# A change to a kernel

A Trainium2 kernel in Tile. Each change is traced through the code before it is run; then its result is given, and at the end why.

## The inputs

From the reference program:

~~~python
D_MODEL = 1024
BATCH = 1
SEQ = 1024
DEPTH = 1
HEAD_DIM = 64
MLA_HEADS = 8
MLA_Q_RANK = 256
MLA_KV_RANK = 128
MLA_NOPE_DIM = 64
MLA_ROPE_DIM = 32
MLA_V_DIM = HEAD_DIM
ROPE_THETA = 10000.0
DIL_HEADS = 8
DIL_PAIRS = ((128, 1), (512, 4), (2048, 16))
DIL_BLOCK = 128
DIL_WIDTH = DIL_HEADS * HEAD_DIM
MLA_WIDTH = MLA_HEADS * MLA_V_DIM
MIX_WIDTH = MLA_WIDTH + DIL_WIDTH
IN_SPLITS = (MLA_Q_RANK, MLA_KV_RANK, MLA_ROPE_DIM, DIL_WIDTH, DIL_WIDTH, DIL_WIDTH)
IN_WIDTH = sum(IN_SPLITS)
D_FF = 2816
CONV_WIDTH = 3
Q_BLOCK = 128
DN_ALPHA = (2.0 * DEPTH) ** 0.25
DN_BETA = (8.0 * DEPTH) ** -0.25
LN_EPS = 1e-5
RMS_EPS = 1e-6
kernel_name = "hybrid_mla_dilated_swa_convffn_deepnorm"
_drawn_inputs = setup_inputs
def setup_inputs(seed: int = 0) -> dict:
    key = jax.random.key(seed)
    ks = jax.random.split(key, 17)
    f32 = jnp.float32
    x = jax.random.normal(ks[0], (BATCH, SEQ, D_MODEL), f32)
    col_scale = jnp.concatenate([jnp.ones((IN_WIDTH - DIL_WIDTH,), f32),
                                 jnp.full((DIL_WIDTH,), DN_BETA, f32)])
    w_in = jax.random.normal(ks[1], (D_MODEL, IN_WIDTH), f32) * D_MODEL ** -0.5 * col_scale
    g_cq = 1.0 + 0.02 * jax.random.normal(ks[2], (MLA_Q_RANK,), f32)
    g_ckv = 1.0 + 0.02 * jax.random.normal(ks[3], (MLA_KV_RANK,), f32)
    w_uq = jax.random.normal(ks[4], (MLA_Q_RANK, MLA_HEADS, MLA_NOPE_DIM + MLA_ROPE_DIM), f32) * MLA_Q_RANK ** -0.5
    w_uk = jax.random.normal(ks[5], (MLA_KV_RANK, MLA_HEADS, MLA_NOPE_DIM), f32) * MLA_KV_RANK ** -0.5
    w_uv = jax.random.normal(ks[6], (MLA_KV_RANK, MLA_HEADS, MLA_V_DIM), f32) * MLA_KV_RANK ** -0.5 * DN_BETA
    w_o = jax.random.normal(ks[7], (MIX_WIDTH, D_MODEL), f32) * MIX_WIDTH ** -0.5 * DN_BETA
    ln1_g = 1.0 + 0.02 * jax.random.normal(ks[8], (D_MODEL,), f32)
    ln1_b = 0.02 * jax.random.normal(ks[9], (D_MODEL,), f32)
    w_up = jax.random.normal(ks[10], (D_MODEL, 2 * D_FF), f32) * D_MODEL ** -0.5 * DN_BETA
    conv_w = jax.random.normal(ks[11], (CONV_WIDTH, 2 * D_FF), f32) * CONV_WIDTH ** -0.5
    conv_b = 0.01 * jax.random.normal(ks[12], (2 * D_FF,), f32)
    w_down = jax.random.normal(ks[13], (D_FF, D_MODEL), f32) * D_FF ** -0.5 * DN_BETA
    ln2_g = 1.0 + 0.02 * jax.random.normal(ks[14], (D_MODEL,), f32)
    ln2_b = 0.02 * jax.random.normal(ks[15], (D_MODEL,), f32)
    return {"x": x, "w_in": w_in, "g_cq": g_cq, "g_ckv": g_ckv, "w_uq": w_uq,
            "w_uk": w_uk, "w_uv": w_uv, "w_o": w_o, "ln1_g": ln1_g, "ln1_b": ln1_b,
            "w_up": w_up, "conv_w": conv_w, "conv_b": conv_b, "w_down": w_down,
            "ln2_g": ln2_g, "ln2_b": ln2_b}
def setup_inputs(seed=0):
    import zlib
    import numpy as np
    out = dict(_drawn_inputs(seed))
    spreads = {}
    factors = {'g_cq': 8.0,
     'g_ckv': 8.0,
     'ln1_g': 8.418,
     'ln1_b': 8.096,
     'conv_b': 27.479,
     'ln2_g': 23.723,
     'ln2_b': 23.681}
    for name, (base, spread) in spreads.items():
        noise = np.random.default_rng([zlib.crc32(name.encode()), seed]).standard_normal(out[name].shape)
        drawn = base * np.exp(spread * noise) if base else spread * noise
        out[name] = __import__('jax').numpy.asarray(drawn.astype(out[name].dtype))
    for name, factor in factors.items():
        out[name] = (out[name] * factor).astype(out[name].dtype)
    return out
~~~

## The kernel

This version passes the check below.

~~~python
import math
from itertools import islice
from contextlib import ExitStack
import numpy as np
import concourse.bass as bass
from concourse import mybir
F32 = mybir.dt.float32
I32 = mybir.dt.int32
F32R = mybir.dt.float32r
AF = mybir.ActivationFunctionType
ALU = mybir.AluOpType
S = 1024
DM = 1024
NT = S // 128
KT = DM // 128
FF = 2816
NF = FF // 128
HEADS = 8
ALPHA = 2.0 ** 0.25
LN_EPS = 1e-5
RMS_EPS = 1e-6
NEG = -1.0e30
def layer_kernel(tc, xT, xn, wqk, wv, wc, gc, wuq, wuk, wuv, wo, lnv, wup, cw, wdn,
                 ident_d, dtab_d, mask_d, cse_d, cso_d, krt_d, out):
    nc = tc.nc
    ctx = ExitStack()
    with ctx:
        ec = ctx.enter_context
        const = ec(tc.tile_pool(name="const", bufs=1))
        k4 = ec(tc.tile_pool(name="k4", bufs=34))
        rot = ec(tc.tile_pool(name="rot", bufs=2))
        small = ec(tc.tile_pool(name="small", bufs=5))
        ps = ec(tc.tile_pool(name="ps", bufs=1, space=bass.MemoryType.PSUM))
        dram = ec(tc.tile_pool(name="dram", bufs=1, space=bass.MemoryType.DRAM))
        def big(name, shape=(128, 1024), dt=F32):
            return k4.tile(list(shape), dt, tag="k4", name=name)
        def raw(name, shape=(128, 1024)):
            return rot.tile(list(shape), F32, tag="raw", bufs=2, name=name)
        region = {}
        def stage(name):
            if region:
                region["cm"].__exit__(None, None, None)
            region["cm"] = tc.tile_pool(name=name, bufs=2)
            region["pool"] = region["cm"].__enter__()
        def rt(name, tag, bufs=2, shape=(128, 1024), dt=F32):
            return region["pool"].tile(list(shape), dt, tag=tag, bufs=bufs, name=name)
        def tt(name):
            return rt(name, "T")
        def wt_tile(name, shape, dt=F32R):
            return rot.tile(list(shape), dt, tag="w", bufs=4, name=name)
        def quart(name, tag, shape=(128, 256)):
            return small.tile(list(shape), F32, tag=tag, bufs=2, name=name)
        def half(name, tag):
            return rt(name, tag, 2, (128, 512), F32R)
        def pS(name):
            return ps.tile([128, 1024], F32, tag="S", bufs=2, name=name)
        def pT(name):
            return ps.tile([128, 512], F32, tag="T", bufs=2, name=name)
        def pO(name):
            return ps.tile([128, 512], F32, tag="O", bufs=1, name=name)
        def pM(name):
            return ps.tile([128, 512], F32, tag="M", bufs=1, name=name)
        def split(hi, lo, src, eng=nc.vector):
            nc.scalar.activation(hi, src, AF.Copy)
            eng.tensor_tensor(lo, src, hi.bitcast(F32), op=ALU.subtract)
        def load_split(name, src, shape, alloc=wt_tile, eng=nc.vector):
            r = raw(name + "_r", shape)
            nc.sync.dma_start(r, src)
            hi = alloc(name + "_h", shape, dt=F32R)
            lo = alloc(name + "_l", shape, dt=F32R)
            split(hi, lo, r, eng)
            return hi, lo
        def load_pair(name, src):
            r = raw(name + "_r", (128, 512))
            nc.sync.dma_start(r, src)
            t = big(name, (128, 2, 512), F32R)
            split(t[:, 0], t[:, 1], r)
            return t[:, 0], t[:, 1]
        def mm3(acc, a, b, first, last):
            nc.tensor.matmul(acc, a[0], b[0], start=first, stop=False)
            nc.tensor.matmul(acc, a[0], b[1], start=False, stop=False)
            nc.tensor.matmul(acc, a[1], b[0], start=False, stop=last)
        def rsqrt(out, v, n, eps):
            x = small.tile([128, n], F32, tag="rx", bufs=2, name="rx")
            y = small.tile([128, n], F32, tag="ry", bufs=2, name="ry")
            t = small.tile([128, n], F32, tag="rt", bufs=2, name="rt")
            nc.vector.tensor_scalar(x, v, eps, None, op0=ALU.add)
            yi = y.bitcast(I32)
            nc.vector.tensor_scalar(yi, x.bitcast(I32), 1, None, op0=ALU.logical_shift_right)
            nc.vector.tensor_scalar(yi, yi, -1.0, float(0x5F3759DF), op0=ALU.mult, op1=ALU.add)
            nc.vector.tensor_scalar(x, x, -0.5, None, op0=ALU.mult)
            for i in range(3):
                if n == 1:
                    nc.vector.tensor_scalar(t, x, y, y, op0=ALU.mult, op1=ALU.mult)
                    nc.vector.tensor_scalar(out if i == 2 else y, t, 1.5, y, op0=ALU.add, op1=ALU.mult)
                    continue
                nc.vector.tensor_tensor(t, y, y, op=ALU.mult)
                nc.vector.tensor_tensor(t, t, x, op=ALU.mult)
                nc.vector.scalar_tensor_tensor(out if i == 2 else y, t, 1.5, y, op0=ALU.add, op1=ALU.mult)
        ident = const.tile([128, 128], F32, name="ident")
        ones = const.tile([128, 128], F32, name="ones")
        gcs = const.tile([128, 3], F32, name="gcs")
        cws = const.tile([128, 2 * NF, 4], F32, name="cws")
        def load_constants():
            nc.sync.dma_start(ident, ident_d)
            nc.gpsimd.memset(ones, 1.0)
            nc.sync.dma_start(gcs, gc)
            nc.sync.dma_start(cws, cw)
        oT = [[dram.tile([8, 128, 256], F32, name=f"oT{k}{j}") for j in range(4)] for k in range(2)]
        vmd = [dram.tile([128, NT, 128], F32, name=f"vmd{i}") for i in range(4)]
        pd = [dram.tile([128, DM], F32, name=f"pd{t}") for t in range(NT)]
        x1d = [dram.tile([128, DM], F32, name=f"x1d{t}") for t in range(NT)]
        class Head:
            def __init__(self, pair, par, ops, table, scale, vt, ready):
                self.ready = ready
                self.pair, self.par, self.ops, self.table, self.scale, self.vt = pair, par, ops, table, scale, vt
                self.P, self.T, self.acc = {}, {}, {}
            def scores(self, qb):
                W = (qb + 1) * 128
                sc = pS("sc")
                n = 1 if W <= 512 else 2
                w = W // n
                ops = self.ops()
                for i, (Q, K) in enumerate(ops):
                    for c in range(n):
                        nc.tensor.matmul(sc[:, c * 512:c * 512 + w], Q[:, qb * 128:qb * 128 + 128],
                                         K[:, c * w:c * w + w], start=(i == 0), stop=(i == len(ops) - 1))
                scv = sc.rearrange("p (a b) -> p a b", a=2)[:, :n, :w]
                tv = self.table()[:, 1024 - W:1024].rearrange("p (a b) -> p a b", a=n)
                m = small.tile([128, 1], F32, tag="m", name="m")
                p = rt("p", f"P{qb}", 1, (128, W))
                pv = p.rearrange("p (a b) -> p a b", a=n)
                nc.vector.tensor_tensor_reduce(out=pv, in0=scv, in1=tv, scale=self.scale(qb), scalar=3.0e38,
                                               op0=ALU.add, op1=ALU.min, accum_out=m)
                den = small.tile([128, 1], F32, tag="den", name="den")
                nc.scalar.activation(p, p, AF.Exp, bias=m, scale=-1.0, accum_out=den)
                rden = small.tile([128, 1], F32, tag="rden", name="rden")
                nc.vector.reciprocal(rden, den)
                nc.gpsimd.tensor_scalar(p, p, rden, 1.0, op0=ALU.mult, op1=ALU.mult)
                self.P[qb] = p
                return len(ops) * n * max(0.107, w / 2370.0)
            def turn(self, j, b):
                T = pT("T")
                n, plan = 0, []
                for kb in (2 * b, 2 * b + 1):
                    qs = [q for q in (2 * j, 2 * j + 1) if q >= kb]
                    plan.append((kb, n, 128 * len(qs)))
                    for q in qs:
                        nc.tensor.transpose(T[:, n:n + 128], self.P[q][:, kb * 128:kb * 128 + 128], ident)
                        n += 128
                ph, pl = half("ph", "ph"), half("pl", "pl")
                split(ph[:, :n], pl[:, :n], T[:, :n])
                self.T[j, b] = ph, pl, plan
                return n / 1170.0
            def mix(self, j, b):
                if b == 0:
                    self.acc[j] = pO("acc")
                acc = self.acc[j]
                ph, pl, plan = self.T.pop((j, b))
                cost = 0.0
                for kb, o, w in plan:
                    dst = acc[:, 256 - w:256]
                    nc.tensor.matmul(dst, self.vt(kb), ph[:, o:o + w], start=(kb == 0), stop=False)
                    nc.tensor.matmul(dst, self.vt(kb), pl[:, o:o + w], start=False, stop=(kb == 2 * j + 1))
                    cost += 0.216
                if b == j:
                    o = quart("o", "o")
                    nc.scalar.activation(o, acc[:, :256], AF.Copy)
                    r = slice(64 * self.par, 64 * self.par + 64)
                    for i in range(2):
                        nc.sync.dma_start(oT[self.pair // 4][j][4 * i + self.pair % 4, r, :], o[64 * i:64 * i + 64, :])
                return cost
        ORDER = (3, 0, 2, 1)
        def pieces(j):
            t = [("turn", b) for b in range(j + 1)]
            x = [("mix", b) for b in range(j + 1)]
            q = [("scores", 0), ("scores", 1)]
            if j == 0:
                return [t[0], q[0], q[1], x[0]]
            r = [t[0], q[0], t[1], x[0], q[1]]
            for b in range(2, j + 1):
                r += [t[b], x[b - 1]]
            return r + [x[j]]
        def run(gen):
            for _ in gen:
                pass
        def chain(*gens):
            for g in gens:
                yield from g
        def attend(heads, fill_of):
            n = len(heads)
            stream = [(i, j) for i in range(n - 2) for j in ORDER]
            stream += [(n - 2, 3), (n - 2, 0), (n - 1, 3), (n - 2, 2), (n - 1, 2), (n - 2, 1), (n - 1, 0), (n - 1, 1)]
            for q in (0, 1):
                heads[0].scores(2 * stream[0][1] + q)
            credit = 0.0
            for k, (i, j) in enumerate(stream):
                h = heads[i]
                if (i < n - 1 and j == 3) or (i, j) == (n - 2, 2):
                    fill, share, whole = fill_of(i, j)
                nxt = stream[k + 1] if k + 1 < len(stream) else None
                ahead = stream[k + 2] if k + 2 < len(stream) else None
                if ahead and ahead[1] == 3 and whole:
                    run(fill)
                for what, b in pieces(j):
                    if what == "scores":
                        if nxt is None:
                            continue
                        while not heads[nxt[0]].ready():
                            credit -= next(fill)
                        credit += share * heads[nxt[0]].scores(2 * nxt[1] + b)
                    elif what == "turn":
                        credit += share * h.turn(j, b)
                    else:
                        credit += share * h.mix(j, b)
                    while credit > 0:
                        c = next(fill, None)
                        if c is None:
                            credit = 0.0
                        elif c == 0.0:
                            break
                        else:
                            credit -= c
            run(fill)
        dq = {}
        def evac_qk(h, g, acc):
            c = slice(g * 512, g * 512 + 512)
            f = rt("stage", "st", 2, (128, 512))
            nc.scalar.activation(f, acc, AF.Copy)
            for i in range(2):
                if g == 0:
                    dq[h, i] = big(f"d{i}", (128, 1024), F32R)
                t = dq[h, i]
                a, b = slice(64 * i, 64 * i + 64), slice(64 - 64 * i, 128 - 64 * i)
                nc.scalar.activation(t[a, c], f[a, :], AF.Copy)
                nc.vector.tensor_tensor(t[b, c], f[a, :], t[a, c].bitcast(F32), op=ALU.subtract)
                yield 0.0
        def swap_q(h):
            t = dq[h, 0]
            u = big("dqs", (128, 1024), F32R)
            nc.gpsimd.dma_start(u[0:64, :], t[64:128, :])
            nc.gpsimd.dma_start(u[64:128, :], t[0:64, :])
            dq[h, 2] = u
        xh, xl = [], []
        def load_x(kt, parts=1):
            r = raw("x_r")
            h, l = big("xh", dt=F32R), big("xl", dt=F32R)
            n = S // parts
            for i in range(parts):
                s = slice(i * n, i * n + n)
                nc.sync.dma_start(r[:, s], xT[kt * 128:kt * 128 + 128, s])
                split(h[:, s], l[:, s], r[:, s])
            xh.append(h)
            xl.append(l)
        def x3(kt, s):
            return xh[kt][:, s], xl[kt][:, s]
        def load_slab(i):
            return load_split("wqk", wqk[i], (128, KT, 128))
        def w3(wt, kt):
            return wt[0][:, kt, :], wt[1][:, kt, :]
        def in_qk(h, pacc):
            wt = load_slab(h)
            for g in range(2):
                acc = pacc("acc_qk")
                for kt in range(KT):
                    mm3(acc, w3(wt, kt), x3(kt, slice(g * 512, g * 512 + 512)), kt == 0, kt == KT - 1)
                    if kt % 2:
                        yield 1.3
                yield from evac_qk(h, g, acc)
            swap_q(h)
        vf, vd = [], {}
        def split_v(pr):
            vd[pr] = [big("vd", (128, 4, 2, 128), F32R) for _ in range(2)]
            for i in range(2):
                f = vf[pr][:, 4 * i:4 * i + 4, :].rearrange("p t (h e) -> p t h e", h=2)
                split(vd[pr][i][:, :, :, 0:64], vd[pr][i][:, :, :, 64:128], f)
                yield 0.0
        def all_banks(name):
            s0, s1, t0, t1, o, m = pS(name), pS(name), pT(name), pT(name), pO(name), pM(name)
            return [t0, t1, m, o, s0[:, :512], s0[:, 512:], s1[:, :512], s1[:, 512:]]
        stage("att")
        vf += [big("vf", (128, NT, 128)) for _ in range(4)]
        accs = all_banks("acc_v")
        for kt in range(KT):
            if kt == 0:
                r, wt = raw("wv_r", (128, 2, 512)), (wt_tile("wv_h", (128, 2, 512)), wt_tile("wv_l", (128, 2, 512)))
                nc.sync.dma_start(r[:, 0], wv[0][:, 0])
                split(wt[0][:, 0], wt[1][:, 0], r[:, 0])
                load_x(0, 4)
                nc.sync.dma_start(r[:, 1], wv[0][:, 1])
                split(wt[0][:, 1], wt[1][:, 1], r[:, 1])
            else:
                if kt % 2 == 0:
                    wt = load_split("wv", wv[kt // 2], (128, 2, 512))
                load_x(kt)
            if kt == 2:
                load_constants()
            for t in range(NT):
                mm3(accs[t], x3(kt, slice(t * 128, t * 128 + 128)), w3(wt, kt % 2), kt == 0, kt == KT - 1)
        for t in range(NT):
            for pr in range(4):
                a, o = accs[t][:, pr * 128:pr * 128 + 128], vf[pr][:, t, :]
                if pr % 2:
                    nc.vector.tensor_copy(o, a)
                else:
                    nc.scalar.activation(o, a, AF.Copy)
        cT, cf = {}, {}
        KE, KO = {}, {}
        rs = const.tile([128, 8], F32, name="rs")
        rq = const.tile([128, 8], F32, name="rq")
        def in_c():
            ms = const.tile([128, 3, 8], F32, name="ms")
            for i in (2, 3, 0, 1):
                wt = load_split("wc", wc[i], (128, KT, 128))
                cf[i] = big("cf")
                if i == 3:
                    krt = tt("krt")
                    nc.sync.dma_start(krt, krt_d)
                for g in range(2):
                    s = slice(g * 512, g * 512 + 512)
                    acc = pT("acc_c")
                    for kt in range(KT):
                        mm3(acc, w3(wt, kt), x3(kt, s), kt == 0, kt == KT - 1)
                    f = rt("stage", "st", 2, (128, 512))
                    if i == 3:
                        nc.vector.tensor_tensor(f[0:64], acc[0:64], krt[0:64, s], op=ALU.mult)
                        nc.vector.tensor_tensor(acc[64:128], acc[64:128], krt[64:128, s], op=ALU.mult)
                        nc.vector.tensor_tensor(cf[i][0:64, s], acc[64:128], f[0:64], op=ALU.add)
                        nc.vector.tensor_tensor(cf[i][64:128, s], acc[64:128], f[0:64], op=ALU.add)
                        continue
                    nc.scalar.activation(cf[i][:, s], acc, AF.Copy, scale=gcs[:, i:i + 1])
                    nc.scalar.activation(f, acc, AF.Square)
                    T = pM("Tms")
                    for q in range(4):
                        nc.tensor.matmul(T[:, q:q + 1], f[:, q * 128:q * 128 + 128], ones[:, 0:1],
                                         start=True, stop=True)
                    nc.vector.tensor_copy(ms[:, i, 4 * g:4 * g + 4], T[:, 0:4])
                mv = small.tile([128, 8], F32, tag="mvc", bufs=1, name="mvc")
                if i == 1:
                    nc.vector.tensor_tensor(mv, ms[:, 0, :], ms[:, 1, :], op=ALU.add)
                    nc.vector.tensor_scalar(mv, mv, 1.0 / 256.0, None, op0=ALU.mult)
                    rsqrt(rq, mv, 8, RMS_EPS)
                    nc.vector.tensor_scalar(rq, rq, -1.0 / math.sqrt(96.0), None, op0=ALU.mult)
                if i == 2:
                    nc.vector.tensor_scalar(mv, ms[:, 2, :], 1.0 / 128.0, None, op0=ALU.mult)
                    rsqrt(rs, mv, 8, RMS_EPS)
            for g in range(2):
                s = slice(g * 512, g * 512 + 512)
                dg = rt("dg", "st", 2, (128, 4, 128))
                T = pO("Tbc")
                for q in range(4):
                    nc.gpsimd.tensor_scalar(dg[:, q], ident, rs[:, 4 * g + q:4 * g + q + 1], 1.0,
                                            op0=ALU.mult, op1=ALU.mult)
                    nc.tensor.matmul(T[:, q * 128:q * 128 + 128], ones, dg[:, q], start=True, stop=True)
                nc.vector.tensor_tensor(cf[2][:, s], cf[2][:, s], T, op=ALU.mult)
        in_c()
        run(split_v(0))
        run(in_qk(0, pT))
        L = {}
        def mla_prepare():
            L["mask"] = big("mask")
            nc.sync.dma_start(L["mask"], mask_d)
            for i, d in enumerate((cse_d, cso_d)):
                L["cs", i] = big("cs")
                nc.sync.dma_start(L["cs", i], d)
            L["uq"] = [load_split("uq", wuq[i], (128, 1024), big, nc.gpsimd) for i in range(2)]
            L["uk"] = load_pair("uk", wuk)
            for i in (0, 1):
                cT[i] = (big("cTh", dt=F32R), big("cTl", dt=F32R))
                for a in range(0, S, 512):
                    c = slice(a, a + 512)
                    split(cT[i][0][:, c], cT[i][1][:, c], cf[i][:, c])
                    yield 0.0
            for i in range(2):
                KE[i], KO[i] = big("KE", dt=F32R), big("KO", dt=F32R)
            for K, r in ((KE, slice(64, 128)), (KO, slice(0, 64))):
                for a in range(0, S, 512):
                    c = slice(a, a + 512)
                    split(K[0][r, c], K[1][r, c], cf[3][r, c])
                    yield 0.0
        def mla_v():
            uv = load_pair("uv", wuv)
            cT[2] = ckv = big("cTh", dt=F32R), big("cTl", dt=F32R)
            for a in range(0, S, 512):
                c = slice(a, a + 512)
                split(ckv[0][:, c], ckv[1][:, c], cf[2][:, c])
                yield 0.0
            for t in range(NT):
                acc = pM("acc_vm")
                s = slice(t * 128, t * 128 + 128)
                mm3(acc, (ckv[0][:, s], ckv[1][:, s]), uv, True, True)
                f = rt("stage", "st", 2, (128, 512))
                nc.scalar.activation(f, acc, AF.Copy)
                for i in range(4):
                    nc.sync.dma_start(vmd[i][:, t, :], f[:, i * 128:i * 128 + 128])
                yield 0.65
        def split_vm(i):
            r = raw("vm_r", (128, NT, 128))
            nc.sync.dma_start(r, vmd[i])
            L["v", i] = [big("vm", (128, 4, 2, 128), F32R) for _ in range(2)]
            for k in range(2):
                f = r[:, 4 * k:4 * k + 4, :].rearrange("p t (h e) -> p t h e", h=2)
                split(L["v", i][k][:, :, :, 0:64], L["v", i][k][:, :, :, 64:128], f)
                yield 0.0
        def mla_qk(h):
            uk, uq, ckv = L["uk"], L["uq"], cT[2]
            c = slice((h // 2) * 128, (h // 2) * 128 + 128)
            for g in range(2):
                s = slice(g * 512, g * 512 + 512)
                acc = pM("acc_k")
                mm3(acc, (uk[0][:, c], uk[1][:, c]), (ckv[0][:, s], ckv[1][:, s]), True, True)
                K, r = (KO, slice(64, 128)) if h % 2 else (KE, slice(0, 64))
                split(K[0][r, s], K[1][r, s], acc[r, :])
                yield 0.65
            c = slice(h * 128, h * 128 + 128)
            qh, ql = big("qh", dt=F32R), big("ql", dt=F32R)
            L["q", h] = qh, ql
            qf = tt("qf")
            for g in range(2):
                s = slice(g * 512, g * 512 + 512)
                acc = pM("acc_q")
                for b in range(2):
                    mm3(acc, (uq[b][0][:, c], uq[b][1][:, c]), (cT[b][0][:, s], cT[b][1][:, s]), b == 0, b == 1)
                nc.vector.tensor_tensor(qf[:, s], acc, L["cs", h % 2][:, s], op=ALU.mult)
                nc.scalar.activation(qh[:, s], qf[:, s], AF.Copy)
                nc.gpsimd.tensor_tensor(ql[:, s], qf[:, s], qh[:, s].bitcast(F32), op=ALU.subtract)
                yield 1.3
            L["done", h] = True
        tabs = {}
        def load_tab(h):
            tabs[h] = tt("tab")
            nc.sync.dma_start(tabs[h], dtab_d[h])
        def dil_head(h):
            return Head(4 + h // 2, h % 2,
                        lambda: [(dq[h, 0], dq[h, 1]), (dq[h, 2], dq[h, 1])], lambda: tabs[h],
                        lambda qb: -0.125, lambda kb: vd[h // 2][kb // 4][:, kb % 4, h % 2, :],
                        lambda: (h, 2) in dq and h // 2 in vd)
        def mla_head(h):
            K = KO if h % 2 else KE
            return Head(h // 2, h % 2,
                        lambda: [(L["q", h][0], K[0]), (L["q", h][0], K[1]), (L["q", h][1], K[0])],
                        lambda: L["mask"], lambda qb: rq[:, qb:qb + 1],
                        lambda kb: L["v", h // 2][kb // 4][:, kb % 4, h % 2, :],
                        lambda: ("done", h) in L)
        wos = {}
        def load_wo(pairs):
            for pr in pairs:
                wos[pr] = load_split("wo", wo[pr], (128, 1024), big, nc.gpsimd)
        def load_o(k, t):
            r = raw("ot", (128, 8, 128))
            nc.sync.dma_start(r, oT[k][t // 2][:, :, (t % 2) * 128:(t % 2) * 128 + 128].rearrange("r p t -> p r t"))
            nc.gpsimd.tensor_tensor(r[:, 0:4], r[:, 0:4], r[:, 4:8], op=ALU.add)
            oh, ol = wt_tile("oh", (128, 4, 128)), wt_tile("ol", (128, 4, 128))
            split(oh, ol, r[:, 0:4])
            return oh, ol
        def project(acc, k, o, c):
            s = slice(c * 512, c * 512 + 512)
            for i in range(4):
                w = wos[4 * k + i]
                mm3(acc, (o[0][:, i, :], o[1][:, i, :]), (w[0][:, s], w[1][:, s]), i == 0, i == 3)
                if i % 2:
                    yield 1.3
        def partial(t):
            o = load_o(1, t)
            yield 0.0
            for c in range(2):
                s = slice(c * 512, c * 512 + 512)
                acc = pM("acc_p")
                yield from project(acc, 1, o, c)
                xr = rt("xr", "st", 2, (128, 512))
                nc.sync.dma_start(xr, xn[t * 128:t * 128 + 128, s])
                nc.vector.scalar_tensor_tensor(xr, xr, ALPHA, acc, op0=ALU.mult, op1=ALU.add)
                nc.sync.dma_start(pd[t][:, s], xr)
        def mla_lead():
            for h in range(7):
                if h == 0:
                    load_wo(range(4, 8))
                if h % 2:
                    yield from split_vm(h // 2 + 1)
                yield from mla_qk(h + 1)
                for t in ((6,), (7,), (0,), (1,), (2,), (3,), (4, 5))[h]:
                    yield from partial(t)
        latent = mla_lead()
        def lead_in():
            for h in range(1, 8):
                if h % 2 == 0:
                    yield from split_v(h // 2)
                if h == 7:
                    yield from mla_v()
                yield from in_qk(h, pM)
            yield from mla_prepare()
            yield from split_vm(0)
            yield from mla_qk(0)
        lead = lead_in()
        def fill_of(i, j):
            if i < 8:
                if i + 1 < 8:
                    load_tab(i + 1)
                return lead, 1.1, i == 7
            if j == 2:
                return chain(latent, early()), 1.2, False
            return latent, 0.6, False
        def load_ln(i):
            r = []
            for k in range(2):
                t = big("lnv")
                nc.sync.dma_start(t, lnv[2 * i + k:2 * i + k + 1, :].to_broadcast([128, DM]))
                r.append(t)
            return r
        def layer_norm(hx, gb, parts=1, dst=None):
            st = small.tile([128, 2, 6], F32, tag="st", name="st")
            for c in range(2):
                nc.vector.bn_stats(st[:, c, :], hx[:, c * 512:c * 512 + 512])
            mv = small.tile([128, 2], F32, tag="mv", name="mv")
            nc.vector.bn_aggr(mv, st)
            nm = small.tile([128, 1], F32, tag="nm", name="nm")
            nc.vector.tensor_scalar(nm, mv[:, 0:1], -1.0, None, op0=ALU.mult)
            for a in range(0, DM, DM // parts):
                c = slice(a, a + DM // parts)
                nc.scalar.activation(hx[:, c], hx[:, c], AF.Identity, bias=nm)
            rs = small.tile([128, 1], F32, tag="rs1", name="rs1")
            rsqrt(rs, mv[:, 1:2], 1, LN_EPS)
            for a in range(0, DM, DM // parts):
                c = slice(a, a + DM // parts)
                nc.vector.scalar_tensor_tensor(hx[:, c], hx[:, c], rs, gb[0][:, c], op0=ALU.mult, op1=ALU.mult)
                eng = nc.vector if parts > 1 and a else nc.gpsimd
                eng.tensor_tensor(hx[:, c], hx[:, c], gb[1][:, c], op=ALU.add)
                nc.sync.dma_start(dst[:, c], hx[:, c])
        def residual1(hx, acc, c):
            s = slice(c * 512, c * 512 + 512)
            nc.vector.tensor_tensor(hx[:, s], hx[:, s], acc, op=ALU.add)
        first = []
        def early():
            load_wo(range(4))
            for t in (6, 7):
                o = load_o(0, t)
                hx = big("hx")
                nc.sync.dma_start(hx, pd[t])
                first.append((t, hx))
                yield 0.0
                for c in range(2):
                    acc = pM("acc_o")
                    yield from project(acc, 0, o, c)
                    residual1(hx, acc, c)
        load_tab(0)
        attend([dil_head(h) for h in range(8)] + [mla_head(h) for h in range(8)], fill_of)
        stage("ffn")
        ln1 = load_ln(0)
        x1T = [[(big("x1h", (128, 2, 512), F32R), big("x1l", (128, 2, 512), F32R)) for _ in range(4)]
               for _ in range(2)]
        def turn_x1(t, hx):
            layer_norm(hx, ln1, 1, x1d[t])
            g, tq = t // 4, t % 4
            for c in range(2):
                T = pT("Tx")
                for i in range(4):
                    nc.tensor.transpose(T[:, i * 128:i * 128 + 128],
                                        hx[:, (4 * c + i) * 128:(4 * c + i) * 128 + 128], ident)
                for kp in range(2):
                    h, l = x1T[g][2 * c + kp]
                    src = T[:, kp * 256:kp * 256 + 256].rearrange("p (a b) -> p a b", a=2)
                    split(h[:, :, tq * 128:tq * 128 + 128], l[:, :, tq * 128:tq * 128 + 128], src)
        for a in first:
            turn_x1(*a)
        for t in (4, 5, 0, 1, 2, 3):
            o = load_o(0, t)
            hx = rt("hx", "A", 4)
            nc.sync.dma_start(hx, pd[t])
            acc = pS("acc_o")
            for c in range(2):
                run(project(acc[:, c * 512:c * 512 + 512], 0, o, c))
            for c in range(2):
                residual1(hx, acc[:, c * 512:c * 512 + 512], c)
            turn_x1(t, hx)
        act = []
        def up(i):
            wt = load_split("wup", wup[i], (128, KT, 128))
            acc = pS("acc_u")
            for g in (1, 0):
                for kt in range(KT):
                    h, l = x1T[g][kt // 2]
                    mm3(acc[:, g * 512:g * 512 + 512], w3(wt, kt), (h[:, kt % 2, :], l[:, kt % 2, :]),
                        kt == 0, kt == KT - 1)
            y = rt("y", "y", 3)
            nc.scalar.activation(y, acc, AF.Identity, scale=cws[:, i, 2:3], bias=cws[:, i, 3:4])
            nc.vector.scalar_tensor_tensor(y[:, 1:], acc[:, :S - 1], cws[:, i, 1:2], y[:, 1:],
                                           op0=ALU.mult, op1=ALU.add)
            nc.vector.scalar_tensor_tensor(y[:, 2:], acc[:, :S - 2], cws[:, i, 0:1], y[:, 2:],
                                           op0=ALU.mult, op1=ALU.add)
            return y
        for f in range(NF):
            ya = up(2 * f)
            yg = up(2 * f + 1)
            nc.scalar.activation(yg, yg, AF.Gelu_apprx_tanh)
            a = big("act") if f < 18 else rt("act", "A", 4)
            nc.vector.tensor_tensor(a, ya, yg, op=ALU.mult)
            act.append(a)
        ln2 = load_ln(1)
        TAIL = 6
        def residual(t, acc):
            xr = rt("x1r", "y", 3)
            nc.sync.dma_start(xr, x1d[t])
            hx = big("h2")
            for c in range(2):
                s = slice(c * 512, c * 512 + 512)
                nc.vector.scalar_tensor_tensor(hx[:, s], xr[:, s], ALPHA, acc[c], op0=ALU.mult, op1=ALU.add)
            return hx
        def finish(t, hx):
            layer_norm(hx, ln2, 2 if t == NT - 1 else 1, out[t * 128:t * 128 + 128, :])
        pending = []
        for g in range(2):
            banks = all_banks("acc_d")
            accs = [banks[4:6], banks[6:8], banks[0:2], banks[2:4]]
            def down(f, tq, wt, ah, al, cs=(0, 1)):
                s = slice(tq * 128, tq * 128 + 128)
                for c in cs:
                    d = slice(c * 512, c * 512 + 512)
                    mm3(accs[tq][c], (ah[:, s], al[:, s]), (wt[0][:, d], wt[1][:, d]), f == 0, f == NF - 1)
            held = []
            for f in range(NF):
                tail = g == 1 and f >= NF - TAIL
                wt = load_split("wdn", wdn[f], (128, 1024), big if tail else wt_tile)
                if tail:
                    hl = big("ahl", (128, 2, 512), F32R)
                    ah, al = hl[:, 0, :], hl[:, 1, :]
                else:
                    ah, al = half("ah", "ph"), half("al", "pl")
                split(ah, al, act[f][:, g * 512:g * 512 + 512])
                if tail:
                    held.append((f, wt, ah, al))
                else:
                    for tq in range(4):
                        down(f, tq, wt, ah, al)
                if g == 1 and f % 4 == 2 and pending:
                    finish(*pending.pop(0))
            for tq in range(4):
                for cs in ((0,), (1,)) if tq == 3 else ((0, 1),):
                    for f, wt, ah, al in held:
                        down(f, tq, wt, ah, al, cs)
                hx = residual(4 * g + tq, accs[tq])
                if g == 0:
                    pending.append((tq, hx))
                else:
                    finish(4 + tq, hx)
        region["cm"].__exit__(None, None, None)
def _constants():
    f = np.float32
    ident = np.eye(128, dtype=f)
    d = (np.arange(128)[:, None] + 896 - np.arange(1024)[None, :]).astype(np.float64)
    c = (((d >= 0) & (d <= 128)).astype(np.float64) + ((d >= 0) & (d <= 512) & (d % 4 == 0))
         + ((d >= 0) & (d % 16 == 0)))
    lnc = np.log(np.where(c > 0, c, 1.0))
    dtab = np.stack([np.where(c > 0, 8.0 * (lnc - 2.0 ** -(h + 1) * d), NEG) for h in range(8)]).astype(f)
    mask = np.where(d >= 0, 0.0, NEG).astype(f)
    freqs = (10000.0 ** (-(np.arange(16) / 16.0))).astype(f)
    ang = (np.arange(S, dtype=f)[:, None] * freqs[None, :]).astype(np.float64)
    cos, sin = np.cos(ang).astype(f), np.sin(ang).astype(f)
    n = np.concatenate([cos, cos, -sin, sin], axis=1)
    krt = np.concatenate([cos.T] * 4 + [-sin.T, sin.T] * 2, axis=0)
    one = np.ones((64, S), f)
    cse = np.concatenate([one, n.T], axis=0)
    cso = np.concatenate([n.T, one], axis=0)
    return ident, dtab, mask, np.ascontiguousarray(cse), np.ascontiguousarray(cso), krt
def _lay_out(x, w_in, g_cq, g_ckv, w_uq, w_uk, w_uv, w_o, ln1_g, ln1_b, w_up, conv_w, conv_b, w_down,
             ln2_g, ln2_b):
    A = lambda a: np.ascontiguousarray(np.asarray(a))
    x, w_in, w_uq = A(x)[0], A(w_in), A(w_uq)
    def slab(w):
        return w.reshape(KT, 128, w.shape[1]).transpose(1, 0, 2)
    qk = []
    for h in range(8):
        c = 64 * h
        qk.append(slab(np.concatenate([w_in[:, 416 + c:480 + c], w_in[:, 928 + c:992 + c]], axis=1)))
    wv = w_in[:, 1440:1952].reshape(4, 2, 128, 512).transpose(0, 2, 1, 3)
    kr, ks = w_in[:, 384:416], np.concatenate([w_in[:, 400:416], w_in[:, 384:400]], axis=1)
    wc = np.stack([slab(w) for w in (w_in[:, :128], w_in[:, 128:256], w_in[:, 256:384],
                                     np.concatenate([kr, kr, ks, ks], axis=1))])
    gc = np.concatenate([A(g_cq), A(g_ckv)]).reshape(3, 128).T
    uq = []
    for h in range(8):
        w = w_uq[:, h]
        rope = np.concatenate([w[:, 64:96], w[:, 80:96], w[:, 64:80]], axis=1)
        uq.append(np.concatenate([w[:, :64], rope] if h % 2 == 0 else [rope, w[:, :64]], axis=1))
    wuq = np.concatenate(uq, axis=1).reshape(2, 128, 1024)
    lnv = np.stack([A(ln1_g), A(ln1_b), A(ln2_g), A(ln2_b)])
    w_up = A(w_up)
    wup, cwl = [], []
    cwb = np.concatenate([A(conv_w), A(conv_b)[None]], axis=0)
    for f in range(NF):
        for b in (0, FF):
            c = slice(b + 128 * f, b + 128 * f + 128)
            wup.append(slab(w_up[:, c]))
            cwl.append(cwb[:, c].T)
    cw = np.stack(cwl, axis=1)
    ident, dtab, mask, cse, cso, krt = _constants()
    return [x.T, x, np.stack(qk), wv, wc, gc, wuq, A(w_uk).reshape(128, 512), A(w_uv).reshape(128, 512),
            A(w_o).reshape(8, 128, 1024), lnv, np.stack(wup), cw, A(w_down).reshape(NF, 128, 1024),
            ident, dtab, mask, cse, cso, krt]
_NAMES = ["xT", "xn", "wqk", "wv", "wc", "gc", "wuq", "wuk", "wuv", "wo", "lnv", "wup", "cw", "wdn",
          "ident", "dtab", "mask", "cse", "cso", "krt"]
def kernel(**inputs):
    import concourse.bacc as _bacc
    import concourse.tile as _tile
    from concourse.bass_utils import run_bass_kernel_spmd as _run
    nc = _bacc.Bacc("TRN2", target_bir_lowering=False, num_devices=1)
    arrays, args = {}, []
    for name, a in zip(_NAMES, _lay_out(**inputs)):
        a = np.ascontiguousarray(a)
        arrays[f"in_{name}"] = a
        args.append(nc.dram_tensor(f"in_{name}", a.shape, mybir.dt.from_np(a.dtype), kind="ExternalInput").ap())
    args.append(nc.dram_tensor("out_0", (1, S, DM), F32, kind="ExternalOutput").ap())
    with _tile.TileContext(nc, schedule_with_timeline_sim=True) as tc:
        layer_kernel(tc, *args[:-1], args[-1].rearrange("b s d -> (b s) d"))
    r = _run(nc, [arrays], core_ids=[0])
    return r.results[0]["out_0"]
~~~

## The check

Each version is built for the chip and then run in the instruction-level simulator with its race detector on. The run must end, and the outputs must be finite and agree with the reference within bounds. A version can fail by a data race, a semaphore race, a deadlock, NaN or inf, wrong values, a read of memory that it has not written, or a refusal by the build. The simulator fills memory that was never written with NaN and refuses most reads of bytes that still belong to an earlier tile. Tile gives a tile its slot at its first write; tiles of one tag take their slots in the order in which the code first writes them, while other ready work may be reordered; a deadlock over slots is found when the kernel is built. The race detector takes semaphore waits and drains, with what follows from them, as order. Queue order serves between TensorE's matmuls and transposes, except in the row-tile case below; on another engine it does not order a compute instruction's write after an earlier compute instruction's read, whatever the distance. It also counts as data races, when nothing orders them, two engines on one PSUM bank and 32-partition quadrant, reads included; two matmuls from different row tiles of one tiling mode into one bank and quadrant; and two Pool instructions in which different Q7 cores both read or both write the same 16 partitions, the cores being counted from each operand's start partition. A wait on an engine's compute instruction covers its earlier compute instructions. Most reads of SBUF or PSUM bytes last written under another tensor's name are refused, padding included.

## Change 1, to the kernel above

~~~diff
--- before.py
+++ after.py
@@ -20,6 +20,7 @@
 LN_EPS = 1e-5
 RMS_EPS = 1e-6
 NEG = -1.0e30
+NS, NTB, NO = 3, 3, 1
 def layer_kernel(tc, xT, xn, wqk, wv, wc, gc, wuq, wuk, wuv, wo, lnv, wup, cw, wdn,
                  ident_d, dtab_d, mask_d, cse_d, cso_d, krt_d, out):
     nc = tc.nc
@@ -27,10 +28,9 @@
     with ctx:
         ec = ctx.enter_context
         const = ec(tc.tile_pool(name="const", bufs=1))
-        k4 = ec(tc.tile_pool(name="k4", bufs=34))
+        k4 = ec(tc.tile_pool(name="k4", bufs=33))
         rot = ec(tc.tile_pool(name="rot", bufs=2))
-        small = ec(tc.tile_pool(name="small", bufs=5))
-        ps = ec(tc.tile_pool(name="ps", bufs=1, space=bass.MemoryType.PSUM))
+        small = ec(tc.tile_pool(name="small", bufs=10))
         dram = ec(tc.tile_pool(name="dram", bufs=1, space=bass.MemoryType.DRAM))
         def big(name, shape=(128, 1024), dt=F32):
             return k4.tile(list(shape), dt, tag="k4", name=name)
@@ -38,12 +38,17 @@
             return rot.tile(list(shape), F32, tag="raw", bufs=2, name=name)
         region = {}
         def stage(name):
+            leave()
+            for k, space in (("sb", bass.MemoryType.SB), ("ps", bass.MemoryType.PSUM)):
+                region[k + "cm"] = tc.tile_pool(name=name + k, bufs=1, space=space)
+                region[k] = region[k + "cm"].__enter__()
+            region["name"] = name
+        def leave():
             if region:
-                region["cm"].__exit__(None, None, None)
-            region["cm"] = tc.tile_pool(name=name, bufs=2)
-            region["pool"] = region["cm"].__enter__()
+                for k in ("ps", "sb"):
+                    region[k + "cm"].__exit__(None, None, None)
         def rt(name, tag, bufs=2, shape=(128, 1024), dt=F32):
-            return region["pool"].tile(list(shape), dt, tag=tag, bufs=bufs, name=name)
+            return region["sb"].tile(list(shape), dt, tag=tag, bufs=bufs, name=name)
         def tt(name):
             return rt(name, "T")
         def wt_tile(name, shape, dt=F32R):
@@ -51,15 +56,30 @@
         def quart(name, tag, shape=(128, 256)):
             return small.tile(list(shape), F32, tag=tag, bufs=2, name=name)
         def half(name, tag):
-            return rt(name, tag, 2, (128, 512), F32R)
+            return rt(name, tag, 3, (128, 512), F32R)
+        BANKS = {"att": {"S": NS, "T": NTB, "O": NO, "M": 1}, "ffn": {"W": 2, "T": 4}}
+        def bank(tag, name, n=512):
+            return region["ps"].tile([128, n], F32, tag=tag, bufs=BANKS[region["name"]][tag], name=name)
         def pS(name):
-            return ps.tile([128, 1024], F32, tag="S", bufs=2, name=name)
+            return bank("S", name)
+        def pW(name):
+            return bank("W", name, 1024)
         def pT(name):
-            return ps.tile([128, 512], F32, tag="T", bufs=2, name=name)
+            return bank("T", name)
         def pO(name):
-            return ps.tile([128, 512], F32, tag="O", bufs=1, name=name)
+            return bank("O", name)
         def pM(name):
-            return ps.tile([128, 512], F32, tag="M", bufs=1, name=name)
+            return bank("M", name)
+        def all_banks(name):
+            r = []
+            for tag in ("T", "M", "O", "S", "W"):
+                for _ in range(BANKS[region["name"]].get(tag, 0)):
+                    if tag == "W":
+                        w = pW(name)
+                        r += [w[:, :512], w[:, 512:]]
+                    else:
+                        r.append(bank(tag, name))
+            return r
         def split(hi, lo, src, eng=nc.vector):
             nc.scalar.activation(hi, src, AF.Copy)
             eng.tensor_tensor(lo, src, hi.bitcast(F32), op=ALU.subtract)
@@ -117,21 +137,21 @@
                 self.P, self.T, self.acc = {}, {}, {}
             def scores(self, qb):
                 W = (qb + 1) * 128
-                sc = pS("sc")
                 n = 1 if W <= 512 else 2
                 w = W // n
                 ops = self.ops()
-                for i, (Q, K) in enumerate(ops):
-                    for c in range(n):
-                        nc.tensor.matmul(sc[:, c * 512:c * 512 + w], Q[:, qb * 128:qb * 128 + 128],
-                                         K[:, c * w:c * w + w], start=(i == 0), stop=(i == len(ops) - 1))
-                scv = sc.rearrange("p (a b) -> p a b", a=2)[:, :n, :w]
-                tv = self.table()[:, 1024 - W:1024].rearrange("p (a b) -> p a b", a=n)
-                m = small.tile([128, 1], F32, tag="m", name="m")
+                tab = self.table()[:, 1024 - W:1024]
                 p = rt("p", f"P{qb}", 1, (128, W))
-                pv = p.rearrange("p (a b) -> p a b", a=n)
-                nc.vector.tensor_tensor_reduce(out=pv, in0=scv, in1=tv, scale=self.scale(qb), scalar=3.0e38,
-                                               op0=ALU.add, op1=ALU.min, accum_out=m)
+                m = 3.0e38
+                for c in range(n):
+                    sc = pS("sc")
+                    k = slice(c * w, c * w + w)
+                    for i, (Q, K) in enumerate(ops):
+                        nc.tensor.matmul(sc[:, :w], Q[:, qb * 128:qb * 128 + 128], K[:, k],
+                                         start=(i == 0), stop=(i == len(ops) - 1))
+                    m0, m = m, small.tile([128, 1], F32, tag="m", name="m")
+                    nc.vector.tensor_tensor_reduce(out=p[:, k], in0=sc[:, :w], in1=tab[:, k], scale=self.scale(qb),
+                                                   scalar=m0, op0=ALU.add, op1=ALU.min, accum_out=m)
                 den = small.tile([128, 1], F32, tag="den", name="den")
                 nc.scalar.activation(p, p, AF.Exp, bias=m, scale=-1.0, accum_out=den)
                 rden = small.tile([128, 1], F32, tag="rden", name="rden")
@@ -275,9 +295,6 @@
                 f = vf[pr][:, 4 * i:4 * i + 4, :].rearrange("p t (h e) -> p t h e", h=2)
                 split(vd[pr][i][:, :, :, 0:64], vd[pr][i][:, :, :, 64:128], f)
                 yield 0.0
-        def all_banks(name):
-            s0, s1, t0, t1, o, m = pS(name), pS(name), pT(name), pT(name), pO(name), pM(name)
-            return [t0, t1, m, o, s0[:, :512], s0[:, 512:], s1[:, :512], s1[:, 512:]]
         stage("att")
         vf += [big("vf", (128, NT, 128)) for _ in range(4)]
         accs = all_banks("acc_v")
@@ -566,7 +583,7 @@
             o = load_o(0, t)
             hx = rt("hx", "A", 4)
             nc.sync.dma_start(hx, pd[t])
-            acc = pS("acc_o")
+            acc = pW("acc_o")
             for c in range(2):
                 run(project(acc[:, c * 512:c * 512 + 512], 0, o, c))
             for c in range(2):
@@ -575,7 +592,7 @@
         act = []
         def up(i):
             wt = load_split("wup", wup[i], (128, KT, 128))
-            acc = pS("acc_u")
+            acc = pW("acc_u")
             for g in (1, 0):
                 for kt in range(KT):
                     h, l = x1T[g][kt // 2]
@@ -642,7 +659,7 @@
                     pending.append((tq, hx))
                 else:
                     finish(4 + tq, hx)
-        region["cm"].__exit__(None, None, None)
+        leave()
 def _constants():
     f = np.float32
     ident = np.eye(128, dtype=f)
~~~

### Trace

1. Hunks in order.
 - `NS, NTB, NO = 3, 3, 1`: new constants.
 - `k4` goes from 34 to 33 bufs, `small` from 5 to 10; the outer `ps` pool goes.
 - `stage`/`leave` open and close an SBUF pool and a PSUM pool per stage.
 - `rt` reads `region["sb"]`; `half` goes from 2 to 3 bufs.
 - `BANKS` and `bank`: S, T, O, M in "att"; W (1024 wide) and T in "ffn". `all_banks` is rebuilt and the old one removed.
 - `scores`: one bank per 512-column half, with the minimum chained through `m0`.
 - `pS` becomes `pW` in the ffn projection and in `up`; the last line calls `leave()`.

2. PSUM space. In "att", 3+3+1+1 = 8 tiles of 2 KiB make 8 banks. In "ffn", W is 2 × 4 KiB = 4 banks and T is 4, again 8. Both fit 16 KiB per partition.

3. Does each stage use only its own tags? "ffn" calls `pT` in `turn_x1`, `pW` in the projection and `up`, and `all_banks`. `early` calls `pM`, but `attend` drains it by `run(fill)` before `stage("ffn")`. `all_banks` in "att" gives T3, M, O, S3, which is 8 for `accs[t]`, t = 0..7. In "ffn" it gives four T, then two W as halves: `banks[4:6]`, `[6:8]`, `[0:2]`, `[2:4]` all exist. No missing key.

4. SBUF space, bytes per partition, small tiles rounded to 32.
 - k4: 33 × 4096 = 135168. rot: 2 × 4096 + 4 × 4096 = 24576.
 - const: 512+512+32+704+32+32+96 = 1920.
 - small: o 2048; m, den, rden, mv, nm, rs1 at 10 × 32 each = 1920; st 10 × 64 = 640; rx, ry, rt 192; mvc 32; total 4832.
 - "att": T 8192, P0..P7 18432, ph and pl 3 × 2048 each = 12288, st 4096; total 43008.
 - Sum 209504. The Trainium skill (SBUF) gives about 208 KiB usable, 212992. That leaves more than 3,000. "ffn" needs A 16384 + y 12288 + ph/pl 12288 = 40960, less than "att". It fits.

5. `scores`, qb = 0: W = 128, n = 1, one `sc`, `m0 = 3.0e38`, same arithmetic as before. qb = 7: W = 1024, n = 2, w = 512; c = 0 covers 0:512 and c = 1 covers 512:1024, seeded with the first `m` as `scalar=m0`. The minimum over both halves results, provided the [128,1] operand seeds the reduction as the immediate did. Widths at qb = 4 are 320, inside one bank. `den` covers all of `p`, written by both reductions. Is the first `m` written before it is read? The first reduction's `accum_out` writes it, and Tile tracks that tile. Scalar and accumulator are different tiles because `m` is allocated anew. Values hold.

6. Accumulation flags: each `sc` is one bank with one group, `start` on i = 0 and `stop` on the last. In `up` and the projection, the two halves of a W tile are separate banks, so the one `start` cannot clear the other's bits.

7. `small` tags m, den, rden at 10: more slots only. `ph`/`pl` at 3 likewise. Fewer slots exist only in `k4`, so its population needs counting.

8. k4 in the attention part. At the start of `attend`: x 16, cf 4, vf 3, vd 2, dq 3 = 28. `in_qk(1)` brings 31 and `split_v(1)` 33. Later, around `mla_v`, the emitted order may ask for more than 33: x 16, cf 4, vd 4, dq of heads 4 to 6 is 9, total 33, then `uv`. Would that block for ever? The tile waits for `dq[4, *]`, whose readers are scores that need `tabs`, `sc`, `P` and `small` tiles, none of them a later k4 tile. Ready work may move ahead, so the slot comes free. The same holds in the latent part: 18 fixed (mask, cs 2, uq 4, uk, cT 6, KE/KO 4), wo 8, v 2, q 4 = 32; `vm` then waits for `q` of a head that can finish by itself.

9. k4 in "ffn". `x1T` is 2 groups × 4 × (h, l) = 16 tiles. `ln1` 2, `first` hx 2 and wo 8 give 28 before the `up` loop; the last twelve go free as `turn_x1` finishes. Then `a = big("act") if f < 18 else rt("act", "A", 4)` puts 18 tiles in k4. Each `act[f]` is read by both g = 0 and g = 1 of the down loop. Each `x1T` tile is read by every `up(i)`, i = 0..43, through `h, l = x1T[g][kt // 2]`. So 16 + 18 = 34 tiles must be live together, exactly the old count. There are now 33 slots.

10. Run the loop. f = 0..16: `act[0..16]` take 17 slots, 16 + 17 = 33, full. f = 17: `ya` = up(34), `yg` = up(35) take two of the three "y" slots. `nc.vector.tensor_tensor(a, ya, yg, ...)` is the first write of `act[17]` and needs a 34th slot.

11. Can later work free one? An `x1T` slot needs the reads of up(43). up(36) takes the third "y" slot. up(37) needs a fourth, held by f = 17's `ya` and `yg` until the blocked multiply. Its `acc` then stays in a W slot. up(38) can fill the other W slot, but its evacuation needs a "y" slot, so up(39) finds no W slot. up(43) is never reached. An `act` slot needs the down loop's g = 1 read, which comes after g = 0's `ph`/`pl` tiles, and those are held for matmuls whose accumulators for tq 0 and 1 are W tiles that come after all the W uses of `up`. The wait is closed: `act[17]` → `x1T` release → up(43) → "y" slot → multiply into `act[17]`. No reordering breaks it.

12. Remaining places: `bass.MemoryType.SB` is a new name whose definition is not printed, so it stays open. Pools exit "ps" then "sb", the reverse of entry, and `leave()` at the end runs before `ctx` closes.

13. Weighing: the arithmetic, banks and bytes close. The slot shortage at f = 17 depends on no schedule, only on 34 live tiles against 33 slots, and is found at build as a cycle. The name `SB` is a small competing risk for a refusal. The forecast is a deadlock.

Verdict before the run: it deadlocks (chance of passing: 3 in 100).

### Result

The version deadlocked.

~~~text
DeadlockException: Deadlock detected!
Tile ah_9842 (needed by I-9844, InstActivation from kernel.py::84) is waiting for a slot of tag 'ph' of pool 'ffnsb' (bufs=3); all of that tag's slots are held by ah_9740, ah_9774, ah_9808.
Tile act_9238 (needed by I-9239, InstTensorTensor from kernel.py::613) is waiting for a slot of tag 'k4' of pool 'k4' (bufs=33); all of that tag's slots are held by act_7181, act_7302, act_7423, act_7544, act_7665, act_7786, act_7907, act_8028, act_8149, act_8270, act_8391, act_8512, act_8633, act_8754, act_8875, act_8996, act_9117, x1h_6486, x1h_6488, x1h_6490, x1h_6492, x1h_6494, x1h_6496, x1h_6498, x1h_6500, x1l_6487, x1l_6489, x1l_6491, x1l_6493, x1l_6495, x1l_6497, x1l_6499, x1l_6501.
Tile y_9354 (needed by I-9355, InstActivation from kernel.py::602) is waiting for a slot of tag 'y' (without tag= or offset=, a tile's tag is its name) of pool 'ffnsb' (bufs=3); all of that tag's slots are held by y_9174, y_9233, y_9295.
Tile acc_u_9426 (needed by I-9427, InstMatmult from kernel.py::100) is waiting for a slot of tag 'W' of pool 'ffnps' (bufs=2); all of that tag's slots are held by acc_u_9305, acc_u_9367.
Tile wup_h_9543 (needed by I-9545, InstActivation from kernel.py::84) is waiting for a slot of tag 'w' of pool 'rot' (bufs=4); all of that tag's slots are held by wup_h_9422, wup_h_9484, wup_l_9423, wup_l_9485.
Tile wup_r_9662 (needed by I-9663, InstDMACopy from kernel.py::88) is waiting for a slot of tag 'raw' of pool 'rot' (bufs=2); all of that tag's slots are held by wup_r_9541, wup_r_9603.
If the tiles on a line above must be live at the same time, raise bufs= for their tag or give some of them another tag.
  line 729, in kernel: with _tile.TileContext(nc, schedule_with_timeline_sim=True) as tc:
~~~

## Trying a fix

Steps 9 to 11 found it: act_9238 is the missing 34th tile; the 33 k4 slots hold sixteen x1h/x1l tiles and seventeen act tiles. Tag "A" must take act[17], so it needs 5 slots for f = 17..21, at both its uses.

~~~diff
--- before.py
+++ after.py
@@ -582,5 +582,5 @@
         for t in (4, 5, 0, 1, 2, 3):
             o = load_o(0, t)
-            hx = rt("hx", "A", 4)
+            hx = rt("hx", "A", 5)
             nc.sync.dma_start(hx, pd[t])
             acc = pW("acc_o")
@@ -610,5 +610,5 @@
             yg = up(2 * f + 1)
             nc.scalar.activation(yg, yg, AF.Gelu_apprx_tanh)
-            a = big("act") if f < 18 else rt("act", "A", 4)
+            a = big("act") if f < 17 else rt("act", "A", 5)
             nc.vector.tensor_tensor(a, ya, yg, op=ALU.mult)
             act.append(a)
~~~

k4 then needs 16 + 17 = 33 slots, and the five remaining act tiles fill "A" once the hx tiles are done. The "ffn" pool grows to 20480 + 12288 + 12288 = 45056 bytes, total 211552 against about 212,800, leaving about 1,200. The down loop peaks below 33 in k4. Remaining risks are that thin margin and the chained minimum in `scores`, whose values have not yet been tested; both look sound. Chance of passing: 86 in 100.

The patched version passed the check.

The run confirms the count in the simulator's check; the patched version was not run on a chip. The patch cures the fault and gives up 4096 more bytes of the "ffn" pool, but no part of the change. "Tag "A" must take act[17]" is too strong: the SBUF pool of "ffn" leaves tag "T" unused, so one slot there (`bufs=1`) would hold it in the same bytes; that was not run. The `hx` hunk was not tested alone.

## Why change 1 failed

The rule comes from the message and the code: tiles live at the same time must not outnumber the tag's `bufs` when none of them can be released before the blocked write. In the kernel before the change, the same `act` and `x1T` lines stood under `bufs=34`, exactly the number live together, so the cut to 33 had no spare slot to take.

On a chip. The build stops while the instructions are being ordered, so no program exists and nothing reaches a chip.

The trace in hindsight. The forecast was right, and steps 9 to 11 decided it. The byte sum in step 4 recounts to 209504, leaving more than 3,000.

The doubt in step 12 over `bass.MemoryType.SB` is settled, because the build got past both pools to the ordering. The proviso in step 5, that a [128,1] operand seeds the minimum, held in the simulator: the patched version keeps those lines of `scores` and its outputs agree with the reference. Step 8's claim that the attention part does not block also held, since the patched version still has 33 slots in `k4` and was built and run to the end.

To carry over. When a change lowers the `bufs` of a tag, count the tiles live together at the fullest point of each stage that uses it, here `x1T` plus `act`, and follow whether any release needs the blocked write first.
